# A change to a kernel

A Trainium2 kernel in Tile. Each change is traced through the code before it is run; then its result is given, and at the end why.

## The inputs

From the reference program:

~~~python
D_MODEL = 1024
BATCH = 1
SEQ = 512
DEPTH = 2
CHUNK = 64
HEAD_DIM = 64
QBLOCK = 128
ROPE_THETA = 10000.0
EPS = 1e-6
NEG = -1e30
A_HEADS = 8
IDX_HEADS = 4
IDX_DIM = 64
IDX_TOPK_MAX = 256
B_HEADS = 8
B_PAST_CHUNKS = 8
B_REL_CLIP = 256
C_HEADS = 8
D_HEADS = 8
D_KV_HEADS = 2
D_GROUP = D_HEADS // D_KV_HEADS
D_WINDOW = 128
D_WINDOW_CHUNKS = -(-D_WINDOW // CHUNK)
D_FF = 2816
CONV_WIDTH = 3
N_EVEN = (DEPTH + 1) // 2
N_ODD = DEPTH // 2
EVEN_SPLITS = (A_HEADS * HEAD_DIM, A_HEADS * HEAD_DIM, A_HEADS * HEAD_DIM,
               IDX_HEADS * IDX_DIM, IDX_DIM, IDX_HEADS,
               B_HEADS * HEAD_DIM, B_HEADS * HEAD_DIM, B_HEADS * HEAD_DIM)
ODD_SPLITS = (C_HEADS * HEAD_DIM, C_HEADS * HEAD_DIM, C_HEADS * HEAD_DIM, C_HEADS,
              D_HEADS * HEAD_DIM, D_KV_HEADS * HEAD_DIM, D_KV_HEADS * HEAD_DIM)
EVEN_IN = sum(EVEN_SPLITS)
ODD_IN = sum(ODD_SPLITS)
EVEN_OUT = (A_HEADS + B_HEADS) * HEAD_DIM
_drawn_inputs = setup_inputs
def setup_inputs(seed: int = 0) -> dict:
    key = jax.random.key(seed)
    ks = jax.random.split(key, 17)
    f32 = jnp.float32
    nrm = lambda k, shape, s: jax.random.normal(k, shape, f32) * s
    return {
        'x': nrm(ks[0], (BATCH, SEQ, D_MODEL), 1.0),
        'norm_mix_g': 1.0 + nrm(ks[1], (DEPTH, D_MODEL), 0.1),
        'norm_ffn_g': 1.0 + nrm(ks[2], (DEPTH, D_MODEL), 0.1),
        'norm_out_g': 1.0 + nrm(ks[3], (D_MODEL,), 0.1),
        'even_w_in': nrm(ks[4], (N_EVEN, D_MODEL, EVEN_IN), D_MODEL ** -0.5),
        'even_w_out': nrm(ks[5], (N_EVEN, EVEN_OUT, D_MODEL), EVEN_OUT ** -0.5),
        'idx_k_ln_g': 1.0 + nrm(ks[6], (N_EVEN, IDX_DIM), 0.1),
        'idx_k_ln_b': nrm(ks[7], (N_EVEN, IDX_DIM), 0.02),
        'rel_bias': nrm(ks[8], (N_EVEN, B_HEADS, 2 * B_REL_CLIP + 1), 0.5),
        'odd_w_in': nrm(ks[9], (N_ODD, D_MODEL, ODD_IN), D_MODEL ** -0.5),
        'odd_w_out': nrm(ks[10], (N_ODD, ODD_OUT, D_MODEL), ODD_OUT ** -0.5),
        'forget_b': jax.random.uniform(ks[11], (N_ODD, C_HEADS), f32, 1.0, 5.0),
        'sinks': nrm(ks[12], (N_ODD, D_HEADS), 1.0),
        'ffn_w_up': nrm(ks[13], (DEPTH, D_MODEL, 2 * D_FF), D_MODEL ** -0.5),
        'ffn_conv_w': nrm(ks[14], (DEPTH, CONV_WIDTH, 2 * D_FF), CONV_WIDTH ** -0.5),
        'ffn_conv_b': nrm(ks[15], (DEPTH, 2 * D_FF), 0.02),
        'ffn_w_down': nrm(ks[16], (DEPTH, D_FF, D_MODEL), D_FF ** -0.5),
    }
def setup_inputs(seed=0):
    import zlib
    import numpy as np
    out = dict(_drawn_inputs(seed))
    spreads = {}
    factors = {'idx_k_ln_b': 4.264, 'sinks': 8.0}
    for name, (base, spread) in spreads.items():
        noise = np.random.default_rng([zlib.crc32(name.encode()), seed]).standard_normal(out[name].shape)
        drawn = base * np.exp(spread * noise) if base else spread * noise
        out[name] = jnp.asarray(drawn.astype(out[name].dtype))
    for name, factor in factors.items():
        out[name] = (out[name] * factor).astype(out[name].dtype)
    return out
~~~

## The kernel

This version passes the check below. Parts that the changes do not touch are left out, as marked.

~~~python
from contextlib import ExitStack
import numpy as np
import concourse.bass as bass
import concourse.tile as tile
from concourse import mybir
from concourse.masks import make_identity
from concourse._compat import with_exitstack
F32 = mybir.dt.float32
F32R = mybir.dt.float32r
AF = mybir.ActivationFunctionType
OP = mybir.AluOpType
PSUM = bass.MemoryType.PSUM
D = 1024
SEQ = 512
NT = SEQ // 128
KD = D // 128
HD = 64
# ... lines 18 to 20 left out
BIG = 1e30
TOPK = 128
NC_FF = 2 * NFF
def stream_plan():
    plan = []
    for g in range(4):
        plan.append(("i", g))
    for g in range(4):
        plan.append(("vB", g))
    for p in range(4):
        plan.append(("qB", p))
        plan.append(("kB", p))
    for nm in ("A1", "vA", "A2"):
        for g in range(4):
            plan.append((nm, g))
    for half in ("oB", "oA"):
        for n in range(2):
            for g in range(2):
                plan.append((half, n, g))
    plan += ffn_plan(0)
    for g in range(4):
        plan.append(("d", g))
    for g in range(4):
        plan.append(("vC", g))
    for p in range(4):
        plan.append(("qC", p))
        plan.append(("kC", p))
    for g in range(4):
        plan.append(("qD", g))
    for half in ("oC", "oD"):
        for n in range(2):
            for g in range(2):
                plan.append((half, n, g))
    plan += ffn_plan(1)
    return plan
def ffn_plan(layer):
    plan = []
    for j in range(NFF):
        plan.append(("g", layer, j))
        plan.append(("u", layer, j))
    for n in range(2):
        for g in range(NFF // 2):
            plan.append(("w", layer, n, g))
    return plan
PLAN = stream_plan()
WIDE = [k for k in PLAN if k[0] not in ("i", "d")]
WIDE_AT = {k: i for i, k in enumerate(WIDE)}
NI = 324
ND = 264
@with_exitstack
def trunk(ctx, tc, a, out):
    nc = tc.nc
    cp = ctx.enter_context(tc.tile_pool(name="const", bufs=1))
    hp = ctx.enter_context(tc.tile_pool(name="resid", bufs=1))
    xp = ctx.enter_context(tc.tile_pool(name="xt", bufs=1))
    wp = ctx.enter_context(tc.tile_pool(name="wts", bufs=4))
    sp = ctx.enter_context(tc.tile_pool(name="scr", bufs=2))
    smp = ctx.enter_context(tc.tile_pool(name="small", bufs=8))
    acc = ctx.enter_context(tc.tile_pool(name="acc", bufs=4, space=PSUM))
    ps2 = ctx.enter_context(tc.tile_pool(name="ps2", bufs=2, space=PSUM))
    def bank(tag, shape=(128, 512)):
        pool = acc if tag == "acc" else ps2
        return pool.tile(list(shape), F32, name=tag, tag=tag)
    h = [hp.tile([128, D], F32, name=f"h{t}") for t in range(NT)]
    for t in range(NT):
        nc.sync.dma_start(h[t], a["x"][t * 128:(t + 1) * 128, :])
    ident = cp.tile([128, 128], F32, name="ident")
# ... lines 88 to 96 stand in the diff
            self.ready = {}
        def issue(self):
            key = PLAN[self.pos]
            self.pos += 1
            if key[0] == "i":
                src, w = a["w_i"][key[1]], 2 * NI
            elif key[0] == "d":
                src, w = a["w_d"][key[1]], 2 * ND
            else:
                src, w = a["w"][WIDE_AT[key]], 1024
            raw = wp.tile([128, 1024], F32, name="raw", tag="raw", bufs=2)
            nc.sync.dma_start(raw[:, :w], src)
            hi = wp.tile([128, 1024], F32R, name="whi", tag="whi")
# ... lines 110 to 112 left out
            self.ready[key] = (hi, lo)
        def ahead(self, n):
            while len(self.ready) < n and self.pos < len(PLAN):
                self.issue()
        def get(self, key, ncol):
            while key not in self.ready:
                self.issue()
            hi, lo = self.ready.pop(key)
# ... lines 121 to 126 stand in the diff
        nc.tensor.matmul(o, ll, rh, start=False, stop=stop)
    xT = [xp.tile([128, KD, SEQ], F32R, name=f"xT{i}") for i in range(2)]
    def hilo(dh, dl, src):
        nc.scalar.activation(dh, src, AF.Copy)
        nc.vector.tensor_tensor(dl, src, dh.bitcast(F32), OP.subtract)
    def load_gain(i):
        g = cp.tile([128, D], F32, name="gain", tag="gain")
        nc.sync.dma_start(g, a["gains"][i:i + 1, :].partition_broadcast(128))
        return g
    epsc = cp.tile([128, 1], F32, name="epsc")
    nc.vector.memset(epsc, EPS)
    def inv_root(dst, v):
        nc.scalar.activation(dst, v, AF.Sqrt, bias=epsc)
        nc.vector.reciprocal(dst, dst)
    def normed(t, g):
        xn = sp.tile([128, D], F32, name="scr", tag="scr")
        ms = smp.tile([128, 1], F32, name="ms", tag="s1")
        nc.scalar.activation(xn, h[t], AF.Square, scale=1.0 / 32.0, accum_out=ms)
        rs = smp.tile([128, 1], F32, name="rs", tag="s1")
# ... lines 146 to 165 stand in the diff
        def piece(t):
            if t == 0:
                hold["w"] = [W.get((name, g), ncol) for g in range(4)]
            tok_piece(hold["w"], t, ncol, evac)
        return [lambda t=t: piece(t) for t in range(NT)]
    def chan_tile(key):
        W.ahead(2)
        wh, wl = W.get(key, 128)
# ... lines 174 to 179 stand in the diff
        t1, t2 = tmp[:, 0, :nh], tmp[:, 1, :nh]
        c = ropeC[:, t, which, :]
        s = ropeS[:, t, which, :]
        if len(c.shape) == 2:
            c = c[:, None, :].to_broadcast([128, nh, HD])
            s = s[:, None, :].to_broadcast([128, nh, HD])
            nc.vector.tensor_tensor(t1, src, c, OP.mult)
            nc.vector.tensor_tensor(t2[:, :, 0:32], src[:, :, 32:64], s[:, :, 0:32], OP.mult)
            nc.vector.tensor_tensor(t2[:, :, 32:64], src[:, :, 0:32], s[:, :, 32:64], OP.mult)
        else:
            n2 = nh // 2
            c = c[:, :, None, :].to_broadcast([128, 2, n2, HD])
            s = s[:, :, None, :].to_broadcast([128, 2, n2, HD])
# ... lines 193 to 195 left out
            nc.vector.tensor_tensor(v1, sv, c, OP.mult)
            nc.vector.tensor_tensor(v2[:, :, :, 0:32], sv[:, :, :, 32:64], s[:, :, :, 0:32], OP.mult)
            nc.vector.tensor_tensor(v2[:, :, :, 32:64], sv[:, :, :, 0:32], s[:, :, :, 32:64], OP.mult)
        for d in (dst if isinstance(dst, list) else [dst]):
            nc.gpsimd.tensor_tensor(d, t1, t2, OP.add)
    def add_resid(t, n, o):
        hs = h[t][:, n * 512:(n + 1) * 512]
# ... lines 203 to 228 stand in the diff
        Ls = [P[:, 64 * i * (i + 1):64 * (i + 1) * (i + 2)] for i in range(NT)]
        for i in range(NT):
            w = 128 * (i + 1)
            s = bank("s")[:, :w]
            q0, q1 = [qk[r0:r0 + 64, b, 0, i * 128:w] for b in range(2)]
            k0, k1 = [qk[r0:r0 + 64, b, 1, 0:w] for b in range(2)]
            mm3(s, q0, q1, k0, k1, True, True)
            L = Ls[i]
            nc.vector.tensor_tensor_reduce(out=L, in0=s, in1=bias[i], scale=1.0, scalar=3e38,
                                           op0=OP.add, op1=OP.min, accum_out=nm[:, i:i + 1])
            nc.scalar.activation(L, L, AF.Exp, scale=-1.0, bias=nm[:, i:i + 1],
                                 accum_out=sm[:, i:i + 1])
        rs = smp.tile([128, NT], F32, name="rs4", tag="s4")
        nc.vector.reciprocal(rs, sm)
# ... lines 243 to 252 stand in the diff
                where[j] = off
                for i in range(j, NT):
                    nc.tensor.transpose(pt[:, off:off + 128], Ls[i][:, j * 128:(j + 1) * 128], ident)
                    off += 128
            th = mp.tile([128, 512], F32R, name="PTh", tag="PTh", bufs=3)
            tl = mp.tile([128, 512], F32R, name="PTl", tag="PTl", bufs=3)
# ... lines 259 to 271 stand in the diff
        Y = job["pair"]["Y"]
        r = slice(64 * e, 64 * e + 64)
        nc.scalar.activation(Y[r], o[64 * (1 - e):64 * (1 - e) + 64], AF.Copy)
        nc.vector.tensor_tensor(Y[r], o[r], Y[r], OP.add)
        if e == 1:
            y = job["pair"]["y"] = mp.tile([128, 2, 512], F32R, name="yT", tag="yT", bufs=5 if ybufs == 2 else 4)
            hilo(y[:, 0], y[:, 1], Y)
    def evac_v(VS, nh):
        def f(t, o):
            ov = o.rearrange("p (h d) -> p h d", h=nh)
            hilo(VS[:, t, :, 0, :], VS[:, t, :, 1, :], ov)
        return f
    def chan_pair(mp, qkey, kkey, store):
        def q():
            qk = mp.tile([128, 2, 2, SEQ], F32R, name="qk", tag="qk", bufs=3)
            store["qk"] = qk
            o = chan_tile(qkey)
            nc.scalar.activation(qk[:, 0, 0], o, AF.Copy, scale=-0.125)
            nc.vector.scalar_tensor_tensor(qk[:, 1, 0], o, -0.125, qk[:, 0, 0].bitcast(F32),
                                           op0=OP.mult, op1=OP.subtract)
        def k():
            qk = store["qk"]
            o = chan_tile(kkey)
            hilo(qk[:, 0, 1], qk[:, 1, 1], o)
        return [q, k]
    gain = load_gain(0)
    W.ahead(1)
# ... lines 299 to 309 stand in the diff
            raw = mp.tile([128, 5, HD], F32, name="ir", tag="Y", bufs=2)
            nc.scalar.activation(raw[:, 0:4].rearrange("p a d -> p (a d)"), o[:, 0:256], AF.Copy)
            nc.vector.tensor_copy(wi[:, t, :], o[:, 320:324])
            st6 = smp.tile([128, 6], F32, name="st6", tag="s6")
            mv = smp.tile([128, 2], F32, name="mv", tag="s2")
            nc.vector.bn_stats(st6, o[:, 256:320])
            nc.vector.bn_aggr(mv, st6)
            rstd = smp.tile([128, 1], F32, name="rstd", tag="s1")
            inv_root(rstd, mv[:, 1:2])
            kk = raw[:, 4]
# ... lines 320 to 336 stand in the diff
        work = {}
        def idx_scores(i):
            w = 128 * (i + 1)
            wk = mp.tile([128, w], F32, name=f"wk{i}", tag=f"wk{i}")
            work[i] = wk
            tmp = mp.tile([128, 2, 512], F32, name="P", tag="P", bufs=2)
            for hh in range(4):
                r0 = 64 * (hh % 2)
                s = bank("s")[:, :w]
                mm3(s, iq[r0:r0 + 64, 0, hh // 2, i * 128:w], iq[r0:r0 + 64, 1, hh // 2, i * 128:w],
                    ik[r0:r0 + 64, 0, 0, 0:w], ik[r0:r0 + 64, 1, 0, 0:w], True, True)
                rl = tmp[:, hh % 2, :w]
                nc.scalar.activation(rl, s, AF.Relu)
                if hh == 0:
                    nc.vector.tensor_scalar(wk, rl, wi[:, i, 0:1], 0.0, op0=OP.mult, op1=OP.add)
                else:
                    nc.vector.scalar_tensor_tensor(wk, rl, wi[:, i, hh:hh + 1], wk, op0=OP.mult, op1=OP.add)
            nc.gpsimd.memset(wk[0:64, w - 64:w], -BIG)
        def topk(i):
# ... lines 356 to 360 left out
            nc.vector.tensor_scalar(wk, wk, -2e38, BIG, op0=OP.is_gt, op1=OP.mult)
            nc.gpsimd.memset(wk[0:64, 128 * i + 64:128 * i + 128], BIG)
        def bias_b(hh):
            def f():
                T = mp.tile([128, 512], F32, name="T", tag="T", bufs=2)
                nc.gpsimd.dma_start(T, a["relb"][hh])
                nc.gpsimd.tensor_scalar(T, T, -1.0, 1.0, op0=OP.mult, op1=OP.mult)
                nc.gpsimd.memset(T[0:64, 448:512], BIG)
                return [T[:, 384 - 128 * i:512] for i in range(NT)]
            return f
        pairs = [{} for _ in range(8)]
        VA = {}
        qkA = {}
        def evac_vA(t, o):
            if t == 0:
                VA["t"] = mp.tile([128, NT, 8, 2, HD], F32R, name="VS", tag="VS", bufs=1)
            evac_v(VA["t"], 8)(t, o)
        def evac_A(half):
            def f(t, o):
# ... lines 380 to 395 stand in the diff
        for i in range(1, NT):
            idx_scores(i)
        fills = []
        for p in range(1, 4):
            fills += chan_pair(mp, ("qB", p), ("kB", p), pairs[p])
        fills += tok_group("A1", 512, evac_A(0))
        fill_b = [fills[n:n + 1] for n in range(6)] + [fills[6:8], fills[8:10]]
        fv = tok_group("vA", 512, evac_vA)
        f2 = tok_group("A2", 512, evac_A(1))
        fill_a = [fv, f2[:2], f2[2:3], f2[3:]]
        items = [("B", hh, fill_b[hh]) for hh in range(8)] + \
                [("A", hh, fill_a[hh] if hh < 4 else []) for hh in range(8)]
# ... lines 408 to 439 stand in the diff
            fp = st.enter_context(tc.tile_pool(name=f"ffn{layer}", bufs=1))
            cw = fp.tile([128, NC_FF, 4], F32, name="cw")
            nc.gpsimd.dma_start(cw, a["conv"][layer])
            act = [fp.tile([128, 2, SEQ], F32R, name=f"act{j}") for j in range(NFF)]
            def conv(o, c, dst):
                nc.scalar.activation(dst, o, AF.Identity, scale=cw[:, c, 2:3], bias=cw[:, c, 3:4])
                nc.vector.scalar_tensor_tensor(dst[:, 1:], o[:, :SEQ - 1], cw[:, c, 1:2], dst[:, 1:],
# ... lines 447 to 458 stand in the diff
            for n in range(2):
                os_ = [bank("acc") for t in range(NT)]
                tail = NFF // 2 - (3 if n == 1 else 0)
                for g in range(tail):
                    W.ahead(2)
                    wh, wl = W.get(("w", layer, n, g), 512)
                    for t in range(NT):
                        for k in range(2):
                            kk = 2 * g + k
                            mm3(os_[t], act[kk][:, 0, t * 128:(t + 1) * 128], act[kk][:, 1, t * 128:(t + 1) * 128],
                                wh[:, k, :], wl[:, k, :], kk == 0, kk == NFF - 1)
                rest = [W.get(("w", layer, n, g), 512) for g in range(tail, NFF // 2)]
                for t in range(NT):
                    for g in range(tail, NFF // 2):
                        wh, wl = rest[g - tail]
                        for k in range(2):
# ... lines 475 to 480 stand in the diff
    gain2 = {}
# ... lines 482 to 488 stand in the diff
        fb = cp.tile([128, 8], F32, name="fb")
        nc.gpsimd.dma_start(fb, a["forget_b"].partition_broadcast(128))
        nsink = cp.tile([128, 8], F32, name="nsink")
        sink = cp.tile([128, 8], F32, name="sink")
        nc.gpsimd.dma_start(sink, a["sinks"].partition_broadcast(128))
        nc.vector.tensor_scalar(nsink, sink, -1.0, None, op0=OP.mult)
        dmask = mp.tile([128, 256], F32, name="dmask")
        nc.vector.memset(dmask, 0.0)
        nc.vector.memset(dmask[0:64, 192:256], BIG)
        nc.vector.memset(dmask[64:128, 0:64], BIG)
        tri = mp.tile([128, SEQ], F32R, name="tri", tag="yT", bufs=4)
        trif = mp.tile([128, SEQ], F32, name="trif", tag="Y")
        nc.gpsimd.memset(trif, 1.0)
        nc.gpsimd.affine_select(out=trif, in_=trif, pattern=[[1, SEQ]], compare_op=OP.is_ge, fill=0.0,
                                base=0, channel_multiplier=-1)
        nc.vector.tensor_copy(tri, trif)
        kdT = mp.tile([128, 2, SEQ], F32R, name="kdT")
        VD = mp.tile([128, NT, 2, 2, HD], F32R, name="VD")
        zf = cp.tile([128, NT, 8], F32, name="zf")
# ... lines 508 to 518 stand in the diff
        lf = cp.tile([128, NT, 8], F32, name="lf")
        nc.vector.tensor_scalar(e1, zf, -1.0, None, op0=OP.mult)
        nc.vector.tensor_tensor(e1, e1, zf, OP.min)
        nc.scalar.activation(e1, e1, AF.Exp)
        nc.scalar.activation(e1, e1, AF.Ln, bias=1.0)
        nc.vector.tensor_scalar(lf, zf, 0.0, None, op0=OP.min)
        nc.vector.tensor_tensor(lf, lf, e1, OP.subtract)
        lfh = cp.tile([128, 2, NT, 8], F32R, name="lfh")
        nc.vector.tensor_copy(lfh[:, 0], lf)
        nc.vector.tensor_tensor(lfh[:, 1], lf, lfh[:, 0].bitcast(F32), OP.subtract)
# ... lines 529 to 534 stand in the diff
                nc.tensor.matmul(pf[:, j * 128:], lfh[:, b, j, :], tri[:, :512 - 128 * j],
                                 start=(j == 0 and b == 0), stop=(j == NT - 1 and b == 1))
        FT = mp.tile([8, SEQ], F32, name="FT", tag="Y")
        FTh = mp.tile([40, SEQ], F32R, name="FTh")
        nc.vector.memset(FTh.bitcast(F32), 0.0)
# ... lines 540 to 552 stand in the diff
            def f():
                sel = mp.tile([40, 128], F32R, name="sel", tag="sel", bufs=2)
                nc.vector.tensor_tensor(sel, ident[:40, hh:hh + 1].to_broadcast([40, 128]),
                                        ident[:40, 32 + hh:33 + hh].to_broadcast([40, 128]), OP.add)
                pb = bank("tp")
                nc.tensor.matmul(pb, sel, FTh, start=True, stop=True)
                gs = []
                Gt = mp.tile([128, 1280], F32, name="G", tag="G")
                for i in range(NT):
                    w = 128 * (i + 1)
                    G = Gt[:, 64 * i * (i + 1):64 * (i + 1) * (i + 2)]
                    nc.scalar.activation(G, pb[:, :w], AF.Identity, bias=nF[:, i, hh:hh + 1])
                    dg = G[:, i * 128:w]
                    nc.gpsimd.affine_select(out=dg, in_=dg, pattern=[[-1, 128]], compare_op=OP.is_ge,
                                            fill=BIG, base=0, channel_multiplier=1)
                    gs.append(G)
                return gs
            return f
        for f in chan_pair(mp, ("qC", 0), ("kC", 0), pairs[0]):
            f()
        fills = []
        for p in range(1, 4):
            fills += chan_pair(mp, ("qC", p), ("kC", p), pairs[p])
        qd = {}
        def evac_qd(t, o):
# ... lines 578 to 605 stand in the diff
            k0 = (i - 1) * 128 if i else 0
            r0 = 64 * g
            nm = smp.tile([128, 4], F32, name="nm", tag="s4")
            sm = smp.tile([128, 4], F32, name="sm", tag="s4")
            P = mp.tile([128, 4, 256], F32, name="P", tag="P", bufs=2)
            Ls = [P[:, 0:2], P[:, 2:4]]
            for hh in range(2):
                s = bank("s", (128, 2, 256))
                L = Ls[hh]
                for e in range(2):
                    j = 2 * hh + e
                    qt = qd[hh]
                    mm3(s[:, e, :nk], qt[r0:r0 + 64, 0, e, i * 128:(i + 1) * 128],
                        qt[r0:r0 + 64, 1, e, i * 128:(i + 1) * 128],
                        kdT[r0:r0 + 64, 0, k0:k0 + nk], kdT[r0:r0 + 64, 1, k0:k0 + nk], True, True)
                for e in range(2):
                    j = 2 * hh + e
# ... lines 623 to 625 left out
                    nc.scalar.activation(L[:, e, :nk], L[:, e, :nk], AF.Exp, scale=-1.0, bias=nm[:, j:j + 1],
                                         accum_out=sm[:, j:j + 1])
            es = smp.tile([128, 4], F32, name="es", tag="s4")
            nc.vector.tensor_tensor(es, nm, sink[:, 4 * g:4 * g + 4], OP.add)
            nc.scalar.activation(es, es, AF.Exp)
            nc.vector.tensor_tensor(sm, sm, es, OP.add)
            rs = smp.tile([128, 4], F32, name="rs4", tag="s4")
            nc.vector.reciprocal(rs, sm)
            for j in range(4):
# ... lines 635 to 643 stand in the diff
                    nc.tensor.transpose(pt[:, j, :], Ls[j // 2][:, j % 2, n * 128:(n + 1) * 128], ident)
# ... lines 645 to 650 stand in the diff
            r = slice(64 * g, 64 * g + 64)
            nc.scalar.activation(Yd[r], o[64 * (1 - g):64 * (1 - g) + 64], AF.Copy)
            nc.vector.tensor_tensor(Yd[r], o[r], Yd[r], OP.add)
# ... lines 654 to 663 stand in the diff
        pend = None
# ... lines 665 to 678 stand in the diff
            gain2["g"] = load_gain(4)
        xn = normed(t, gain2["g"])
        nc.sync.dma_start(out[t * 128:(t + 1) * 128, :], xn)
    ffn(1, after1)
def _layout(inp):
    f = {k: np.ascontiguousarray(v) for k, v in inp.items()}
    w0, w1 = f["even_w_in"][0], f["odd_w_in"][0]
    wo0, wo1 = f["even_w_out"][0], f["odd_w_out"][0]
    up, dn = f["ffn_w_up"], f["ffn_w_down"]
    qa, ka, va, qi, ki, wi, qb, kb, vb = [int(v) for v in np.cumsum([0, 512, 512, 512, 256, 64, 4, 512, 512])]
    qc, kc, vc, fc, qd, kd, vd = [int(v) for v in np.cumsum([0, 512, 512, 512, 8, 512, 128])]
# ... lines 690 to 692 left out
    def chan(w, c0):
        return w[:, c0:c0 + 128].reshape(KD, 128, 128).transpose(1, 0, 2).reshape(128, 1024)
    def r(c0, n):
        return np.arange(c0, c0 + n)
    dperm = np.concatenate([r(64 * (4 * g + j), 64) for j in range(4) for g in range(2)])
    wo1d = wo1[512:][dperm]
    def one(key):
        nm = key[0]
        if nm == "vB":
            return tok(w0, key[1], r(vb, 512))
        if nm == "qB":
            return chan(w0, qb + 128 * key[1])
        if nm == "kB":
            return chan(w0, kb + 128 * key[1])
        if nm == "vA":
            return tok(w0, key[1], r(va, 512))
        if nm in ("A1", "A2"):
            o = 0 if nm == "A1" else 256
            return tok(w0, key[1], np.concatenate([r(qa + o, 256), r(ka + o, 256)]))
        if nm == "oB":
            return tok(wo0[512:], key[2], r(512 * key[1], 512))
        if nm == "oA":
            return tok(wo0[:512], key[2], r(512 * key[1], 512))
        if nm == "vC":
            return tok(w1, key[1], r(vc, 512))
        if nm == "qC":
            return chan(w1, qc + 128 * key[1])
        if nm == "kC":
            return chan(w1, kc + 128 * key[1])
        if nm == "qD":
            return tok(w1, key[1], qd + dperm)
        if nm == "oC":
            return tok(wo1[:512], key[2], r(512 * key[1], 512))
        if nm == "oD":
            return tok(wo1d, key[2], r(512 * key[1], 512))
        if nm == "g":
            return chan(up[key[1]], 128 * key[2])
        if nm == "u":
            return chan(up[key[1]], DFF + 128 * key[2])
        if nm == "w":
            return tok(dn[key[1]], key[3], r(512 * key[2], 512))
        raise KeyError(key)
# ... lines 735 to 739 left out
    arr["w_i"] = np.stack([tok(w0, g, r(qi, NI)) for g in range(4)])
# ... lines 741 to 749 left out
    inv = (np.float32(1.0) / np.power(np.float32(10000.0), np.arange(0, HD, 2, dtype=np.float32) / np.float32(HD)))
# ... lines 751 to 755 left out
    for nm, tab in (("ropeC", C), ("ropeS", S)):
        both = np.stack([tab * sc, tab], axis=1)
        arr[nm] = both.reshape(NT, 128, 2, HD).transpose(1, 0, 2, 3)
    return {k: np.ascontiguousarray(v, dtype=np.float32) for k, v in arr.items()}
def kernel(**inputs):
# ... lines 761 to 765 left out
    aps = {k: nc.dram_tensor(f"in_{k}", v.shape, mybir.dt.from_np(v.dtype), kind="ExternalInput").ap()
           for k, v in data.items()}
    out = nc.dram_tensor("out_y", (SEQ, D), F32, kind="ExternalOutput").ap()
# ... lines 769 to 772 left out
~~~

## The check

Each version is built for the chip and then run in the instruction-level simulator with its race detector on. The run must end, and the outputs must be finite and agree with the reference within bounds. A version can fail by a data race, a semaphore race, a deadlock, NaN or inf, wrong values, a read of memory that it has not written, or a refusal by the build. The simulator fills memory that was never written with NaN and refuses most reads of bytes that still belong to an earlier tile. Tile gives a tile its slot at its first write; tiles of one tag take their slots in the order in which the code first writes them, while other ready work may be reordered; a deadlock over slots is found when the kernel is built.

## Change 1, to the kernel above

~~~diff
--- before.py
+++ after.py
@@ -88,9 +88,6 @@
     make_identity(nc, ident)
     ropeC = cp.tile([128, NT, 2, HD], F32, name="ropeC")
     ropeS = cp.tile([128, NT, 2, HD], F32, name="ropeS")
-    cmask = cp.tile([128, 128], F32, name="cmask")
-    nc.vector.memset(cmask, 0.0)
-    nc.vector.memset(cmask[0:64, 64:128], BIG)
     class Stream:
         def __init__(self):
             self.pos = 0
@@ -121,6 +118,22 @@
             k = 1024 // ncol if ncol in (128, 512) else 2
             return [x[:, :k * ncol].rearrange("p (k c) -> p k c", k=k) for x in (hi, lo)]
     W = Stream()
+    class Later:
+        def __init__(self):
+            self.q = []
+        def push(self, n, fn):
+            self.q.append([n, fn])
+        def tick(self):
+            for e in self.q:
+                e[0] -= 1
+            due = [e for e in self.q if e[0] <= 0]
+            self.q = [e for e in self.q if e[0] > 0]
+            for e in due:
+                e[1]()
+        def drain(self):
+            while self.q:
+                self.q.pop(0)[1]()
+    later = Later()
     def mm3(o, lh, ll, rh, rl, start, stop):
         nc.tensor.matmul(o, lh, rh, start=start, stop=False)
         nc.tensor.matmul(o, lh, rl, start=False, stop=False)
@@ -146,20 +159,23 @@
         inv_root(rs, ms)
         nc.vector.scalar_tensor_tensor(xn, h[t], rs, g, op0=OP.mult, op1=OP.mult)
         return xn
-    def norm_tile(t, g):
+    def norm_tile(t, g, lag):
         xn = normed(t, g)
-        for q in range(2):
-            pt = bank("tp", (128, 4, 128))
-            for k in range(4):
-                nc.tensor.transpose(pt[:, k, :], xn[:, (4 * q + k) * 128:(4 * q + k + 1) * 128], ident)
-            hilo(xT[0][:, 4 * q:4 * q + 4, t * 128:(t + 1) * 128],
-                 xT[1][:, 4 * q:4 * q + 4, t * 128:(t + 1) * 128], pt)
+        def turn():
+            for q in range(2):
+                pt = bank("tp", (128, 4, 128))
+                for k in range(4):
+                    nc.tensor.transpose(pt[:, k, :], xn[:, (4 * q + k) * 128:(4 * q + k + 1) * 128], ident)
+                hilo(xT[0][:, 4 * q:4 * q + 4, t * 128:(t + 1) * 128],
+                     xT[1][:, 4 * q:4 * q + 4, t * 128:(t + 1) * 128], pt)
+        later.push(lag, turn)
     def tok_piece(ws, t, ncol, evac):
         o = bank("acc")
         for k in range(KD):
             wh, wl = ws[k // 2]
             mm3(o[:, :ncol], xT[0][:, k, t * 128:(t + 1) * 128], xT[1][:, k, t * 128:(t + 1) * 128],
                 wh[:, k % 2, :], wl[:, k % 2, :], k == 0, k == KD - 1)
+        later.tick()
         evac(t, o[:, :ncol])
     def tok_group(name, ncol, evac):
         hold = {}
@@ -174,6 +190,7 @@
         o = bank("acc")
         for k in range(KD):
             mm3(o, wh[:, k, :], wl[:, k, :], xT[0][:, k, :], xT[1][:, k, :], k == 0, k == KD - 1)
+        later.tick()
         return o
     def rope(src, t, which, dst, nh):
         tmp = sp.tile([128, 2, 8, HD], F32, name="scr", tag="scr")
@@ -203,26 +220,25 @@
         nc.vector.tensor_tensor(hs, o, hs, OP.add)
     def out_half(name, ys, after=None):
         hold = {}
-        def piece(t):
-            if t == 0:
-                hold["w"] = {(n, g): W.get((name, n, g), 512) for n in range(2) for g in range(2)}
-            for n in range(2):
-                o = bank("acc")
-                for k in range(4):
-                    wh, wl = hold["w"][(n, k // 2)]
-                    y = ys[k]
-                    mm3(o, y[:, 0, t * 128:(t + 1) * 128], y[:, 1, t * 128:(t + 1) * 128],
-                        wh[:, k % 2, :], wl[:, k % 2, :], k == 0, k == 3)
-                add_resid(t, n, o)
-            if after is not None:
+        def piece(t, n):
+            if t == 0 and n == 0:
+                hold["w"] = {(m, g): W.get((name, m, g), 512) for m in range(2) for g in range(2)}
+            o = bank("acc")
+            for k in range(4):
+                wh, wl = hold["w"][(n, k // 2)]
+                y = ys[k]
+                mm3(o, y[:, 0, t * 128:(t + 1) * 128], y[:, 1, t * 128:(t + 1) * 128],
+                    wh[:, k % 2, :], wl[:, k % 2, :], k == 0, k == 3)
+            later.tick()
+            add_resid(t, n, o)
+            if after is not None and n == 1:
                 after(t)
-        return [lambda t=t: piece(t) for t in range(NT)]
+        return [lambda t=t, n=n: piece(t, n) for t in range(NT) for n in range(2)]
     def load_rope():
         nc.sync.dma_start(ropeC, a["ropeC"])
         nc.sync.dma_start(ropeS, a["ropeS"])
     def a_scores(mp, job):
         qk, r0, bias = job["qk"], job["r0"], job["bias"]
-        bias = bias() if callable(bias) else bias
         nm = smp.tile([128, NT], F32, name="nm", tag="s4")
         sm = smp.tile([128, NT], F32, name="sm", tag="s4")
         P = mp.tile([128, 1280], F32, name="P", tag="P", bufs=2)
@@ -243,10 +259,9 @@
         for i in range(NT):
             nc.gpsimd.tensor_scalar(Ls[i], Ls[i], rs[:, i:i + 1], 1.0, op0=OP.mult, op1=OP.mult)
         return Ls
-    def a_finish(mp, job, Ls, ybufs=2):
-        packs = [[0], [1, 3], [2]]
+    def a_finish(mp, job, Ls, fills, ybufs=2):
         where = {}
-        for pk in packs:
+        def turn(pk):
             pt = bank("tp")
             off = 0
             for j in pk:
@@ -259,13 +274,19 @@
             hilo(th[:, :off], tl[:, :off], pt[:, :off])
             for j in pk:
                 where[j] = (th, tl, where[j])
+        turn([0])
+        turn([1, 3])
+        for f in fills:
+            f()
+        turn([2])
         o = bank("acc")
-        for j in range(NT):
+        order = [0, 1, 3, 2]
+        for j in order:
             th, tl, off = where[j]
             n = 512 - 128 * j
             v = job["V"][:, j].rearrange("p a d -> p (a d)")
             nc.tensor.matmul(o[:, j * 128:512], v, th[:, off:off + n], start=j == 0, stop=False)
-            nc.tensor.matmul(o[:, j * 128:512], v, tl[:, off:off + n], start=False, stop=j == NT - 1)
+            nc.tensor.matmul(o[:, j * 128:512], v, tl[:, off:off + n], start=False, stop=j == order[-1])
         e = job["e"]
         if e == 0:
             job["pair"]["Y"] = mp.tile([128, 512], F32, name="Y", tag="Y", bufs=ybufs)
@@ -299,11 +320,12 @@
     load_rope()
     with ExitStack() as st:
         mp = st.enter_context(tc.tile_pool(name="mix0", bufs=1))
-        lng = cp.tile([128, 2, HD], F32, name="lng")
+        cmask = mp.tile([128, 128], F32, name="cmask")
+        nc.vector.memset(cmask, 0.0)
+        nc.vector.memset(cmask[0:64, 64:128], BIG)
+        lng = mp.tile([128, 2, HD], F32, name="lng")
         nc.sync.dma_start(lng, a["idx_ln"].partition_broadcast(128))
         wi = cp.tile([128, NT, 4], F32, name="wi")
-        for t in range(NT):
-            norm_tile(t, gain)
         iq = mp.tile([128, 2, 2, SEQ], F32R, name="qk", tag="qk", bufs=3)
         ik = mp.tile([128, 2, 2, SEQ], F32R, name="qk", tag="qk", bufs=3)
         def evac_idx(t, o):
@@ -320,17 +342,24 @@
             nc.vector.tensor_scalar(kk, o[:, 256:320], mv[:, 0:1], rstd, op0=OP.subtract, op1=OP.mult)
             nc.vector.tensor_tensor(kk, kk, lng[:, 0], OP.mult)
             nc.vector.tensor_tensor(kk, kk, lng[:, 1], OP.add)
-            qr = sp.tile([128, 6, HD], F32, name="scr2", tag="scr2", bufs=1)
+            qr = sp.tile([128, 6, HD], F32, name="scr2", tag="scr2", bufs=2)
             rope(raw, t, 1, qr[:, 0:5], 5)
             nc.gpsimd.tensor_copy(qr[:, 5], qr[:, 4])
-            pt = bank("tp", (128, 4, 128))
-            for b in range(3):
-                nc.tensor.transpose(pt[:, b, :], qr[:, 2 * b:2 * b + 2].rearrange("p a d -> p (a d)"), ident)
-            ts_ = slice(t * 128, (t + 1) * 128)
-            hilo(iq[:, 0, :, ts_], iq[:, 1, :, ts_], pt[:, 0:2])
-            hilo(ik[:, 0, 0, ts_], ik[:, 1, 0, ts_], pt[:, 2])
-        for f in tok_group("i", NI, evac_idx):
-            f()
+            def turn():
+                pt = bank("tp", (128, 4, 128))
+                for b in range(3):
+                    nc.tensor.transpose(pt[:, b, :], qr[:, 2 * b:2 * b + 2].rearrange("p a d -> p (a d)"), ident)
+                ts_ = slice(t * 128, (t + 1) * 128)
+                hilo(iq[:, 0, :, ts_], iq[:, 1, :, ts_], pt[:, 0:2])
+                hilo(ik[:, 0, 0, ts_], ik[:, 1, 0, ts_], pt[:, 2])
+            later.push(2, turn)
+        norm_tile(0, gain, 0)
+        later.tick()
+        fi = tok_group("i", NI, evac_idx)
+        for t in range(NT):
+            if t < NT - 1:
+                norm_tile(t + 1, gain, 1)
+            fi[t]()
         VB = mp.tile([128, NT, 8, 2, HD], F32R, name="VS", tag="VS", bufs=1)
         for f in tok_group("vB", 512, evac_v(VB, 8)):
             f()
@@ -380,16 +409,18 @@
                 if t == 0:
                     for p in range(2):
                         qkA[2 * half + p] = mp.tile([128, 2, 2, SEQ], F32R, name="qk", tag="qk", bufs=3)
-                qr = sp.tile([128, 8, HD], F32, name="scr2", tag="scr2", bufs=1)
+                qr = sp.tile([128, 8, HD], F32, name="scr2", tag="scr2", bufs=2)
                 rope(o.rearrange("p (a d) -> p a d", a=8), t, slice(0, 2), qr, 8)
-                pt = bank("tp", (128, 2, 2, 128))
-                for b in range(4):
-                    nc.tensor.transpose(pt[:, b // 2, b % 2, :],
-                                        qr[:, 2 * b:2 * b + 2].rearrange("p a d -> p (a d)"), ident)
-                for p in range(2):
-                    qk = qkA[2 * half + p]
-                    ts_ = slice(t * 128, (t + 1) * 128)
-                    hilo(qk[:, 0, :, ts_], qk[:, 1, :, ts_], pt[:, :, p, :])
+                def turn():
+                    pt = bank("tp", (128, 2, 2, 128))
+                    for b in range(4):
+                        nc.tensor.transpose(pt[:, b // 2, b % 2, :],
+                                            qr[:, 2 * b:2 * b + 2].rearrange("p a d -> p (a d)"), ident)
+                    for p in range(2):
+                        qk = qkA[2 * half + p]
+                        ts_ = slice(t * 128, (t + 1) * 128)
+                        hilo(qk[:, 0, :, ts_], qk[:, 1, :, ts_], pt[:, :, p, :])
+                later.push(1, turn)
             return f
         for f in chan_pair(mp, ("qB", 0), ("kB", 0), pairs[0]):
             f()
@@ -408,32 +439,38 @@
         def finish_pair_list(lo_):
             return [pairs[lo_ + p]["y"] for p in range(4)]
         pend = None
+        nb = {0: bias_b(0)()}
         for kind, hh, fs in items:
             p = hh // 2
             if kind == "B":
                 job = dict(qk=pairs[p]["qk"], r0=64 * (hh % 2), e=hh % 2, pair=pairs[p],
-                           V=VB[:, :, hh], bias=bias_b(hh))
+                           V=VB[:, :, hh], bias=nb.pop(hh))
+                if hh < 7:
+                    nb[hh + 1] = bias_b(hh + 1)()
             else:
                 if hh == 0:
+                    later.drain()
                     for i in (1, 2, 3):
                         topk(i)
                 if hh == 4:
+                    later.drain()
                     oB = out_half("oB", finish_pair_list(0))
                 if hh >= 4:
-                    fs = [oB[hh - 4]]
+                    fs = oB[2 * (hh - 4):2 * (hh - 4) + 2]
                 job = dict(qk=qkA[p], r0=64 * (hh % 2), e=hh % 2, pair=pairs[4 + p],
                            bias=[cmask, work[1], work[2], work[3]])
             Ls = a_scores(mp, job)
+            late = pend is None or (kind == "A" and hh == 0)
             if pend is not None:
-                a_finish(mp, *pend)
-            for f in fs:
+                a_finish(mp, *pend, [] if late else fs)
+            for f in fs if late else []:
                 f()
             if kind == "A":
                 job["V"] = VA["t"][:, :, hh]
             pend = (job, Ls)
-        a_finish(mp, *pend)
+        a_finish(mp, *pend, [])
         gain = load_gain(1)
-        for f in out_half("oA", finish_pair_list(4), after=lambda t: norm_tile(t, gain)):
+        for f in out_half("oA", finish_pair_list(4), after=lambda t: norm_tile(t, gain, 2)):
             f()
     def ffn(layer, after):
         with ExitStack() as st:
@@ -447,12 +484,30 @@
                                                op0=OP.mult, op1=OP.add)
                 nc.vector.scalar_tensor_tensor(dst[:, 2:], o[:, :SEQ - 2], cw[:, c, 0:1], dst[:, 2:],
                                                op0=OP.mult, op1=OP.add)
+            def part(ws, o, c0, c1):
+                wh, wl = ws
+                for k in range(KD):
+                    mm3(o[:, c0:c1], wh[:, k, :], wl[:, k, :], xT[0][:, k, c0:c1], xT[1][:, k, c0:c1],
+                        k == 0, k == KD - 1)
+            early = {}
+            for key in (("g", layer, 0), ("u", layer, 0), ("g", layer, 1)):
+                ws = W.get(key, 128)
+                o = bank("acc")
+                part(ws, o, 0, 256)
+                early[key] = (ws, o)
+            later.drain()
+            def up(key):
+                if key in early:
+                    ws, o = early.pop(key)
+                    part(ws, o, 256, 512)
+                    return o
+                return chan_tile(key)
             for j in range(NFF):
                 tmp = sp.tile([128, 2, SEQ], F32, name="scr", tag="scr")
-                g = chan_tile(("g", layer, j))
+                g = up(("g", layer, j))
                 conv(g, j, tmp[:, 0])
                 nc.scalar.activation(tmp[:, 0], tmp[:, 0], AF.Silu)
-                u = chan_tile(("u", layer, j))
+                u = up(("u", layer, j))
                 conv(u, NFF + j, tmp[:, 1])
                 nc.vector.tensor_tensor(tmp[:, 0], tmp[:, 0], tmp[:, 1], OP.mult)
                 hilo(act[j][:, 0], act[j][:, 1], tmp[:, 0])
@@ -475,6 +530,7 @@
                             kk = 2 * g + k
                             mm3(os_[t], act[kk][:, 0, t * 128:(t + 1) * 128], act[kk][:, 1, t * 128:(t + 1) * 128],
                                 wh[:, k, :], wl[:, k, :], kk == 0, kk == NFF - 1)
+                    later.tick()
                     add_resid(t, n, os_[t])
                     if n == 1:
                         after(t)
@@ -482,7 +538,7 @@
     def after0(t):
         if t == 0:
             gain2["g"] = load_gain(2)
-        norm_tile(t, gain2["g"])
+        norm_tile(t, gain2["g"], 1 if t < 3 else 2)
     ffn(0, after0)
     with ExitStack() as st:
         mp = st.enter_context(tc.tile_pool(name="mix1", bufs=1))
@@ -508,11 +564,13 @@
         def evac_d(t, o):
             hilo(VD[:, t, :, 0, :], VD[:, t, :, 1, :], o[:, 128:256].rearrange("p (a d) -> p a d", a=2))
             nc.vector.tensor_tensor(zf[:, t, :], o[:, 256:264], fb, OP.add)
-            qr = sp.tile([128, 2, HD], F32, name="scr2", tag="scr2", bufs=1)
+            qr = sp.tile([128, 2, HD], F32, name="scr2", tag="scr2", bufs=2)
             rope(o[:, 0:128].rearrange("p (a d) -> p a d", a=2), t, 1, qr, 2)
-            pt = bank("tp", (128, 128))
-            nc.tensor.transpose(pt, qr.rearrange("p a d -> p (a d)"), ident)
-            hilo(kdT[:, 0, t * 128:(t + 1) * 128], kdT[:, 1, t * 128:(t + 1) * 128], pt)
+            def turn():
+                pt = bank("tp", (128, 128))
+                nc.tensor.transpose(pt, qr.rearrange("p a d -> p (a d)"), ident)
+                hilo(kdT[:, 0, t * 128:(t + 1) * 128], kdT[:, 1, t * 128:(t + 1) * 128], pt)
+            later.push(2, turn)
         for f in tok_group("d", ND, evac_d):
             f()
         e1 = cp.tile([128, NT, 8], F32, name="e1")
@@ -529,6 +587,7 @@
         VC = mp.tile([128, NT, 8, 2, HD], F32R, name="VS", tag="VS", bufs=1)
         vC = tok_group("vC", 512, evac_v(VC, 8))
         vC[0]()
+        vC[1]()
         pf = bank("acc")[:8, :]
         for j in range(NT):
             for b in range(2):
@@ -540,13 +599,12 @@
         nc.vector.tensor_copy(FT, pf)
         nc.vector.tensor_copy(FTh[0:8], FT)
         nc.vector.tensor_tensor(FTh[32:40], FT, FTh[0:8].bitcast(F32), OP.subtract)
-        vC[1]()
+        vC[2]()
         nF = cp.tile([128, NT, 8], F32, name="nF")
         pt = bank("tp", (128, NT, 8))
         for t in range(NT):
             nc.tensor.transpose(pt[:, t, :], FT[:, t * 128:(t + 1) * 128], ident[:8, :8])
         nc.vector.tensor_scalar(nF, pt, -1.0, None, op0=OP.mult)
-        vC[2]()
         vC[3]()
         pairs = [{} for _ in range(4)]
         def bias_c(hh):
@@ -578,28 +636,35 @@
             if t == 0:
                 for g in range(2):
                     qd[g] = mp.tile([128, 2, 2, SEQ], F32R, name="qk", tag="qk", bufs=3)
-            qr = sp.tile([128, 8, HD], F32, name="scr2", tag="scr2", bufs=1)
+            qr = sp.tile([128, 8, HD], F32, name="scr2", tag="scr2", bufs=2)
             rope(o.rearrange("p (a d) -> p a d", a=8), t, 0, qr, 8)
-            pt = bank("tp", (128, 4, 128))
-            for b in range(4):
-                nc.tensor.transpose(pt[:, b, :], qr[:, 2 * b:2 * b + 2].rearrange("p a d -> p (a d)"), ident)
-            ts_ = slice(t * 128, (t + 1) * 128)
-            for g in range(2):
-                hilo(qd[g][:, 0, :, ts_], qd[g][:, 1, :, ts_], pt[:, 2 * g:2 * g + 2, :])
+            def turn():
+                pt = bank("tp", (128, 4, 128))
+                for b in range(4):
+                    nc.tensor.transpose(pt[:, b, :], qr[:, 2 * b:2 * b + 2].rearrange("p a d -> p (a d)"), ident)
+                ts_ = slice(t * 128, (t + 1) * 128)
+                for g in range(2):
+                    hilo(qd[g][:, 0, :, ts_], qd[g][:, 1, :, ts_], pt[:, 2 * g:2 * g + 2, :])
+            later.push(1, turn)
         fills += tok_group("qD", 512, evac_qd)
         fill_c = [fills[n:n + 1] for n in range(6)] + [fills[6:8], fills[8:10]]
         pend = None
+        nb = {0: bias_c(0)()}
         for hh in range(8):
             p = hh // 2
             job = dict(qk=pairs[p]["qk"], r0=64 * (hh % 2), e=hh % 2, pair=pairs[p],
-                       V=VC[:, :, hh], bias=bias_c(hh))
+                       V=VC[:, :, hh], bias=nb.pop(hh))
             Ls = a_scores(mp, job)
+            if hh < 7:
+                nb[hh + 1] = bias_c(hh + 1)()
             if pend is not None:
-                a_finish(mp, *pend, ybufs=1)
-            for f in fill_c[hh]:
-                f()
+                a_finish(mp, *pend, fill_c[hh], ybufs=1)
+            else:
+                for f in fill_c[hh]:
+                    f()
             pend = (job, Ls)
-        a_finish(mp, *pend, ybufs=1)
+        a_finish(mp, *pend, [], ybufs=1)
+        later.drain()
         oC = out_half("oC", [pairs[p]["y"] for p in range(4)])
         def d_scores(i, g):
             nk = 256 if i else 128
@@ -635,9 +700,9 @@
                 l = Ls[j // 2][:, j % 2, :nk]
                 nc.gpsimd.tensor_scalar(l, l, rs[:, j:j + 1], 1.0, op0=OP.mult, op1=OP.mult)
             return Ls
-        def d_finish(i, g, Ls, Yd):
+        def d_finish(i, g, Ls, Yd, fills):
             blocks = [i - 1, i] if i else [0]
-            o = bank("acc", (128, 4, 128))
+            pts = []
             for n, b in enumerate(blocks):
                 pt = bank("tp", (128, 4, 128))
                 for j in range(4):
@@ -645,6 +710,12 @@
                 th = mp.tile([128, 4, 128], F32R, name="PTh", tag="PTh", bufs=3)
                 tl = mp.tile([128, 4, 128], F32R, name="PTl", tag="PTl", bufs=3)
                 hilo(th, tl, pt)
+                pts.append((th, tl))
+            for f in fills:
+                f()
+            o = bank("acc", (128, 4, 128))
+            for n, b in enumerate(blocks):
+                th, tl = pts[n]
                 v = VD[:, b, g].rearrange("p a d -> p (a d)")
                 nc.tensor.matmul(o, v, th, start=n == 0, stop=False)
                 nc.tensor.matmul(o, v, tl, start=False, stop=n == len(blocks) - 1)
@@ -654,10 +725,10 @@
         ydt = mp.tile([128, 4, 2, SEQ], F32R, name="VS", tag="VS", bufs=1)
         yd = [ydt[:, j] for j in range(4)]
         Yds = {}
-        def d_end(i, g, Ls):
+        def d_end(i, g, Ls, fills):
             if g == 0:
                 Yds[i] = mp.tile([128, 4, 128], F32, name="Y", tag="Y")
-            d_finish(i, g, Ls, Yds[i])
+            d_finish(i, g, Ls, Yds[i], fills)
             if g == 1:
                 for j in range(4):
                     hilo(yd[j][:, 0, i * 128:(i + 1) * 128], yd[j][:, 1, i * 128:(i + 1) * 128], Yds[i][:, j])
@@ -665,14 +736,14 @@
         units = [(i, g) for i in range(NT) for g in range(2)]
         for n, (i, g) in enumerate(units):
             Ls = d_scores(i, g)
-            if n < 4:
+            if pend is not None:
+                d_end(*pend, [oC[n]])
+            else:
                 oC[n]()
-            if pend is not None:
-                d_end(*pend)
             pend = (i, g, Ls)
-        d_end(*pend)
+        d_end(*pend, [])
         gain = load_gain(3)
-        for f in out_half("oD", yd, after=lambda t: norm_tile(t, gain)):
+        for f in out_half("oD", yd, after=lambda t: norm_tile(t, gain, 2)):
             f()
     def after1(t):
         if t == 0:
~~~

### Trace

1. Hunks in order.
- `cmask` leaves `const`.
- `Later`: a queue of deferred closures.
- `norm_tile`: the `tp` transposes into `xT` are deferred.
- `tok_piece`, `chan_tile`: `tick` added.
- `out_half`: 8 pieces of one `acc` bank each.
- `a_scores`: `bias` arrives already built.
- `a_finish`: fills go before `turn([2])`, order 0,1,3,2.
- `cmask`, `lng` move into `mix0`.
- `evac_idx`: `scr2` bufs 2, lag 2; the first norms are interleaved.
- `evac_A`: lag 1.
- A/B loop: `T` prefetch, two drains.
- `ffn`: three early half banks, a drain, a `tick` in the down loop.
- `after0` lags; `evac_d` lag 2; `vC` moved; `evac_qd` lag 1.
- C loop: `G` prefetch.
- `d_finish`, `d_end`: fills added.

2. Is `xT` written before the first projections read it?
- `norm_tile(0, gain, 0)` pushes count 0, and the `tick` runs turn 0.
- t=0: push norm 1; `fi[0]` reads columns 0:128; its tick runs turn 1; idx0 is pushed with 2.
- t=1: the tick runs turn 2; idx0 drops to 1; idx1 takes the second `scr2` slot.
- t=2: the tick runs idx0 and turn 3 before `qr` 2 needs a slot.
- t=3: idx1 runs. vB pieces 0 and 1 run idx2 and idx3.

All of this precedes `idx_scores`. At most two `qr` are live. Each `xn` is consumed by the tick before `rope` takes `scr`.

3. `T` (bufs 2): `bias_b(hh+1)()` precedes `a_scores(hh)`, so T(hh) and T(hh+1) are live. The slot reused is that of T(hh-1), whose readers were traced a trip earlier.

4. B loop and tag `qk` (bufs 3).
- hh=0 is `late` and runs qB1. hh=1 runs kB1 inside `a_finish`, before hh=2 reads `pairs[1]["qk"]`. Pairs 2 and 3 follow the same pattern.
- hh=6 runs A1 t0 and t1. The t1 tick first writes `qkA[0]`, `qkA[1]` while only qB3 is live: three slots.
- hh=7 runs t2 and t3. Turn 3 remains, and `later.drain()` at A hh=0 runs it before `a_scores`.

5. A loop.
- hh=0 is `late`, so `a_finish(B7, [])` reads `VB` before `evac_vA` takes the single `VS` slot.
- hh=1 runs A2 t0 and t1. `qkA[2]` takes qB3's slot. `qkA[3]` takes that of `qkA[0]`, last read by `a_scores` at hh=1, already traced.
- hh=2 and 3 run turns 1 and 2. The drain at hh=4 runs turn 3 before `qkA[2]` is read.

6. A count disagrees with `yT` bufs 5. Finishing A3 at hh=4 asks for a sixth tile while four B tiles live until `oB[7]` at hh=7. Can `oB[7]` still run?
- `acc` order: oB0, oB1, o(A3), oB2, oB3, o(A4), oB4, oB5, o(A5), oB6, oB7, o(A6).
- o(A3) drains into pair 5's `Y`; only the following `hilo` stalls.
- o(A4) and o(A5) drain into the second `Y` slot.
- The third `Y` is needed only after o(A6), which now comes behind oB7.

So oB7 completes, frees four `yT` slots, and no cycle forms.

7. `a_finish` accumulation. j=0 with `start` writes all 512 columns; j=1, 3, 2 add to subranges, and `stop` sits on j=2. Pack [1,3] is 384+128=512 columns. Three `PTh`/`PTl` pairs match bufs 3, and fills never use those tags. Each `tp` tile is emptied by its own `hilo`.

8. `out_half` with lag 2. `after(t)` fires at n=1, after both `add_resid` calls on `h[t]`. Two ticks later, in piece (t+1,1), turn t runs before `xn(t+1)` is taken. Turns 0 to 2 run there. Turn 3 outlives the `mix` pool but touches only `xn`, `tp`, `ident` and `xT`, which sit in outer pools.

9. `ffn` early banks.
- `part(ws, o, 0, 256)` reads token tiles 0 and 1, both written by step 8.
- `later.drain()` writes tile 3 before any `part(ws, o, 256, 512)`.
- Does the second `start` on the same bank damage columns 0:256? The Trainium skill, "PSUM — Partial Sum Buffer", states that such a matmul clears the bank's written-bits, not the data, and that matmuls land in issue order. The first group ends at k=7 and nothing adds to it later, so `conv` reads 512 correct columns.
- Three of four `acc` banks and three of four `whi` slots are held. All three second halves are traced before the first `chan_tile`, `("u", layer, 1)`, calls `W.ahead(2)`.

10. `after0`. At n=1 the ticks of t=1, 2, 3 run turns 0, 1, 2. Turn 3 has lag 2: d piece 0 lowers it, piece 1 runs it, and piece 3 is the first reader of columns 384:512. Meanwhile `xn3` and the `rope` scratch of piece 0 fill the two `scr` slots; turn 3 frees one before piece 1's scratch. The `kdT` turns run at d2, d3, `vC[0]`, `vC[1]`, well ahead of `d_scores`.

11. C loop. `G` has one buffer. `bias_c(hh+1)()` is called after `a_scores(hh)`, so the readers of G(hh) precede the new writer. `pb` holds one `tp` slot only until those readers finish. `nF` and `FTh` are written before `bias_c(0)()`. `qd[0]`, `qd[1]` are first written at hh=6 with only qC3 live. The last turn is run by the drain before `oC`.

12. D loop. Eight units meet eight `oC` pieces: n=0 runs `oC[0]` directly, n=1..7 pass `oC[n]` to `d_end`. Two `PTh` pairs are live out of 3. `o` is taken after the fill and starts at n=0. In `ffn(1)` `after1` pushes nothing, so those ticks are empty.

13. SBUF per partition, in bytes, with small tiles padded to 32.
- `resid` 16384, `xt` 32768.
- `wts` 8192+16384+16384=40960. The `lo` tile's lines are left out; four buffers like `whi` are counted.
- `scr` 8192+4096, `small` 5×8×32=1280.
- `const` 512+4096+4096+32+64+96+384+256+128=9664.
- Base: 113344.
- `mix1`: 1024+16384+2048+4096+4096+2048+16384+24576+1024+5120+10240+12288=99328. Total 212672.
- `mix0`: 97792. Total 211136.
- `ffn`: 22×4096+704=90816. Total 204160.

The Trainium skill, "SBUF — State Buffer", gives about 208 KiB usable, about 212,800 bytes. `mix1` fits by about 150 bytes: it grows by 2048 for `scr2` and gains 1024 from the moved `cmask` and `lng`. PSUM stays at 4+2+2 banks.

14. No certain fault came out of the trace. The narrowest point is the margin of about 150 bytes in `mix1`, which rests on an approximate limit and would show as a build refusal. Next comes a slot cycle around `yT`, closed by oB7 preceding o(A6). The riskiest new access is the second `part` on a half-filled bank, closed by `later.drain()` and by the finished first group. The version is expected to pass.

Verdict before the run: it passes the check (chance of passing: 75 in 100).

### Result

The version passed the check.

## Why change 1 passed

A near version deadlocked:

~~~text
DeadlockException: Deadlock detected!
Tile gain_5421 (needed by I-5422, InstDMACopy from kernel.py::147) is waiting for a slot of tag 'gain' (without tag= or offset=, a tile's tag is its name) of pool 'const' (bufs=1); all of that tag's slots are held by gain_2874.
Tile VS_1912 (needed by I-1913, InstActivation from kernel.py::143) is waiting for a slot of tag 'VS' (without tag= or offset=, a tile's tag is its name) of pool 'mix0' (bufs=1); all of that tag's slots are held by VS_417.
[cut]
~~~

From that version to this one:

~~~diff
--- before.py
+++ after.py
@@ -461,9 +461,9 @@
                            bias=[cmask, work[1], work[2], work[3]])
             Ls = a_scores(mp, job)
+            late = pend is None or (kind == "A" and hh == 0)
             if pend is not None:
-                a_finish(mp, *pend, fs)
-            else:
-                for f in fs:
-                    f()
+                a_finish(mp, *pend, [] if late else fs)
+            for f in fs if late else []:
+                f()
             if kind == "A":
                 job["V"] = VA["t"][:, :, hh]
~~~

The weakest point is tag `VS` in `mix0`, which has `bufs=1`. `VB` and `VA["t"]` share that slot. The change moves the fills inside `a_finish`, ahead of `o = bank("acc")` and the matmuls that read `job["V"]`. At A hh=0 the pending job is head B7, the last reader of `VB`, and the fills are the four `vA` pieces. `late = pend is None or (kind == "A" and hh == 0)` passes `[]` there and runs the pieces afterwards, so `VB` is released before `evac_vA` writes.

The near version passed `fs` at that trip. Each `vA` piece takes an `acc` bank, four of four. Each bank is emptied only by `hilo` into `VA["t"]`, which needs the slot of `VB`. `VB` is freed only by B7's matmuls, whose `o` needs a fifth `acc` bank. The message fits: `VS_1912`, needed by the activation `I-1913`, waits for the slot held by `VS_417`; the printed code gives tag `VS` in `mix0` to two tiles only, so these are `VA["t"]` and `VB`. The `gain_5421` wait is likely downstream of that stall.

The rule comes from the code and the message: a tile takes its slot at first write, only after every reader of the holder has run. A deadlock found at build gives no program. The passing version on a chip: not run.

The trace in hindsight. Step 5 decided it, naming `late` and the single `VS` slot, though it did not follow the cycle through the four `acc` banks. Step 14 ranked the SBUF margin, `yT` and the half-filled bank above it, while the near run broke at `VS`. The sums of step 13 recount to 113344, 99328, 97792 and 90816. They rested on left-out lines: the `lo` tile, `NFF` and the body of `topk`. The result settles that `mix1` fits, that no slot cycle forms around `yT`, and that the simulator accepts the second `start` of step 9; on a chip that is not run.

To carry over. When filler work is moved ahead of a consumer in a Tile kernel, check each trip for a filler that first writes a `bufs=1` tag whose present holder that consumer still reads, and count the PSUM banks the filler holds while it waits.
